# A change to a kernel

A Trainium2 kernel in raw Bass. Each change is traced through the code before it is run; then its result is given, and at the end why.

## The inputs

From the reference program:

~~~python
D_MODEL = 2048
BATCH = 1
SEQ = 512
DEPTH = 1
DEC_BATCH = 1
DEC_SEQ = 32
PAST_LEN = 256
CHUNK = 64
N_META = 16
MIX_WIDTH = D_MODEL
HEAD_DIM = 128
ATTN_WIDTH = MIX_WIDTH // 2
CONV_WIDTH = MIX_WIDTH - ATTN_WIDTH
N_HEADS = ATTN_WIDTH // HEAD_DIM
CONV_GROUP = 128
CONV_K = 3
D_FF = ((8 * D_MODEL // 3 + 255) // 256) * 256
IN_WIDTH = 3 * ATTN_WIDTH + 3 * CONV_WIDTH
SPLITS = [ATTN_WIDTH, 2 * ATTN_WIDTH, 3 * ATTN_WIDTH, 3 * ATTN_WIDTH + CONV_WIDTH, 3 * ATTN_WIDTH + 2 * CONV_WIDTH]
Q_BLOCK = 128
EPS = 1e-6
SB_SCALE = HEAD_DIM ** -0.5
kernel_name = "hymba_stickbreak_shortconv_stream_step"
_drawn_inputs = setup_inputs
def setup_inputs(seed: int = 0) -> dict:
    key = jax.random.key(seed)
    ks = jax.random.split(key, 20)
    f32 = jnp.float32
    def nrm(k, shape, scale):
        return jax.random.normal(k, shape, f32) * scale
    def gain(k, shape):
        return 1.0 + 0.05 * jax.random.normal(k, shape, f32)
    return {
        "x_prompt": nrm(ks[0], (BATCH, SEQ, D_MODEL), 1.0),
        "x_sample": nrm(ks[1], (DEC_BATCH, DEC_SEQ, D_MODEL), 1.0),
        "cache_k": nrm(ks[2], (DEPTH, DEC_BATCH, PAST_LEN, N_HEADS, HEAD_DIM), 1.0),
        "cache_v": nrm(ks[3], (DEPTH, DEC_BATCH, PAST_LEN, N_HEADS, HEAD_DIM), 1.0),
        "state_conv": nrm(ks[4], (DEPTH, DEC_BATCH, CONV_K - 1, CONV_WIDTH), 1.0),
        "meta": nrm(ks[5], (N_META, D_MODEL), 1.0),
        "w_in": nrm(ks[6], (DEPTH, D_MODEL, IN_WIDTH), D_MODEL ** -0.5),
        "w_out": nrm(ks[7], (DEPTH, MIX_WIDTH, D_MODEL), MIX_WIDTH ** -0.5),
        "conv_w": nrm(ks[8], (DEPTH, CONV_K, CONV_WIDTH), CONV_K ** -0.5),
        "g_pre_mix": gain(ks[9], (DEPTH, D_MODEL)),
        "g_post_mix": gain(ks[10], (DEPTH, D_MODEL)),
        "g_attn_out": gain(ks[11], (DEPTH, ATTN_WIDTH)),
        "g_conv_out": gain(ks[12], (DEPTH, CONV_WIDTH)),
        "g_pre_ffn": gain(ks[13], (DEPTH, D_MODEL)),
        "g_post_ffn": gain(ks[14], (DEPTH, D_MODEL)),
        "w_gate": nrm(ks[15], (DEPTH, D_MODEL, D_FF), D_MODEL ** -0.5),
        "w_up": nrm(ks[16], (DEPTH, D_MODEL, D_FF), D_MODEL ** -0.5),
        "w_down": nrm(ks[17], (DEPTH, D_FF, D_MODEL), D_FF ** -0.5),
    }
def setup_inputs(seed=0):
    import zlib
    import numpy as np
    out = dict(_drawn_inputs(seed))
    spreads = {}
    factors = {}
    for name, (base, spread) in spreads.items():
        noise = np.random.default_rng([zlib.crc32(name.encode()), seed]).standard_normal(out[name].shape)
        drawn = base * np.exp(spread * noise) if base else spread * noise
        out[name] = __import__('jax').numpy.asarray(drawn.astype(out[name].dtype))
    for name, factor in factors.items():
        out[name] = (out[name] * factor).astype(out[name].dtype)
    return out
~~~

## The kernel

This version passes the check below. Parts that the changes do not touch are left out, as marked.

~~~python
from contextlib import ExitStack
import concourse.bass as bass
from concourse import mybir
F32 = mybir.dt.float32
F32R = mybir.dt.float32r
ALU = mybir.AluOpType
ACT = mybir.ActivationFunctionType
P = 128
EPS = 1e-6
def build_layer(nc, x_prompt, x_sample, cache_k, cache_v, state_conv, meta, w_in, w_out, conv_w,
                g_pre_mix, g_post_mix, g_attn_out, g_conv_out, g_pre_ffn, g_post_ffn,
                w_gate, w_up, w_down,
                y_prompt, y_sample, new_k_prompt, new_v_prompt, new_conv_prompt,
                new_k_sample, new_v_sample, new_conv_sample, h_scratch):
    D = x_prompt.shape[2]
    SEQ = x_prompt.shape[1]
    NMETA = meta.shape[0]
    TP = NMETA + SEQ
    TS = x_sample.shape[1]
    T = TP + TS
    HALF = T // 2
    LATE = slice(NMETA, T)
    LHALF = (T - NMETA) // 2
    KC = D // P
    HEADS = cache_k.shape[3]
    GROUPS = conv_w.shape[2] // P
    PAST = cache_k.shape[2]
    DFF = w_gate.shape[2]
    TAIL = TP % P
    MAIN = TP - TAIL
    QB = MAIN // P
    SCALE = float(P) ** -0.5
    assert ((T - NMETA) % 4, QB, TAIL, TS, PAST, HEADS, GROUPS) == (0, 4, 16, 32, 2 * P, 8, 8)
    TK = 8
    LEAD = 3
    SLOTS = 4
    PAIR_T = 12
    IN_T = PAIR_T * (HEADS + GROUPS) // 2
    OUT_T = 2 * KC
    FB = 4
    NFB = DFF // P // FB
    FF_T = FB * 4 + KC // 2
    FF_CH = 2 * FB + KC
    CH_OUT = IN_T // 2
    CH_FF = CH_OUT + KC
    T_OUT = IN_T
    T_FF = IN_T + OUT_T
    B1, B3 = 512, 512 + 384
    B2 = 1024
    BT = B2 + 256
    BC = BT + QB * TAIL
    BTT = BC + 2 * TS
# ... lines 53 to 58 stand in the diff
    C_PREFFN, C_POSTFFN = 88, 104
    NCOL = 120
    with ExitStack() as ctx:
        def sb(name, shape, dt=F32):
            return ctx.enter_context(nc.sbuf_tensor(name, shape, dt))
        def sem(name):
            return ctx.enter_context(nc.semaphore(name))
        act_hi = sb("act_hi", [P, KC, T], F32R)
        act_lo = sb("act_lo", [P, KC, T], F32R)
# ... lines 68 to 77 left out
        buf_e = sb("buf_e", [P, T])
        ff_hi = sb("ff_hi", [P, FB, T], F32R)
        ff_lo = sb("ff_lo", [P, FB, T], F32R)
        ident = sb("ident", [P, P])
        neg1_r = sb("neg1", [P, P], F32R)
        neg1 = neg1_r[:, :].bitcast(F32)
        cols = sb("cols", [P, NCOL])
        eps = sb("eps", [P, 1])
        sq_sums = sb("sq_sums", [P, 2, QB + 1])
# ... lines 87 to 113 left out
        end = D + 4 * T + P
        squares_out = misc[:, end:end + D].rearrange("p (s n) -> p s n", s=2)
        assert end + D <= at
        squares = [buf_e[:, LATE], w_raw[:, RAW:RAW + T - NMETA]]
        y_tok = w_raw[:, 0:4 * (QB + 1) * P].rearrange("p (s j f) -> p s j f", s=4, j=5)
        ps = ctx.enter_context(nc.psum_tensor("ps", [P, 8, 512], F32))
        acc = [ps[:, 2 * s:2 * s + 2, 0:HALF] for s in range(2)]
        acc_late = [ps[:, 2 * s:2 * s + 2, 0:LHALF] for s in range(2)]
        def x_bank(c, j):
            n = P if j < QB else TAIL + TS
# ... lines 124 to 130 stand in the diff
        cols_turned = sem("cols_turned")
        cols_ready = sem("cols_ready")
        x_turned = sem("x_turned")
# ... lines 134 to 137 left out
        x_squared = sem("x_squared")
        x_summed = sem("x_summed")
        diag_ready = sem("diag_ready")
# ... lines 141 to 143 left out
        ms_ready = sem("ms_ready")
# ... lines 145 to 148 left out
        lo_ready = sem("lo_ready")
        first_used = sem("first_used")
        chunk_done = sem("chunk_done")
        chunk_copied = sem("chunk_copied")
# ... lines 153 to 161 left out
        ends_copied = sem("ends_copied")
# ... lines 163 to 181 left out
        n2_log = sem("n2_log")
# ... lines 183 to 197 left out
        f_split = sem("f_split")
# ... lines 199 to 208 left out
        def tile_no(phase, k):
            per, r, first = phase
# ... lines 211 to 213 left out
        def loads_of(phase, k):
            per, r, first = phase
            return r * (per // 2) + (first + k) // 2 + 1
        def tile_used(phase, k):
            per, r, first = phase
# ... lines 219 to 241 left out
        def round_weights(phase, k):
            t = tile_no(phase, k)
            nc.scalar.wait_ge(w_loaded[k % 2], 16 * loads_of(phase, k))
            if not known(t) or t >= SLOTS:
                nc.scalar.wait_ge(*tile_used(phase, k - SLOTS))
            nc.scalar.copy(w_hi[:, k % SLOTS, :], raw_slot(k)).then_inc(hi_ready, 1)
        def rest_of_weights(phase, k):
            t = tile_no(phase, k)
            nc.vector.wait_ge(hi_ready, t + 1)
            nc.vector.tensor_tensor(w_lo[:, k % SLOTS, :], raw_slot(k),
                                    w_hi[:, k % SLOTS, :].bitcast(F32),
                                    ALU.subtract).then_inc(lo_ready, 1)
        def multiply(slot, nk, width, col, x_hi, x_lo, x_at, out, ks, first, last):
            half = out.shape[2]
            token = T - 2 * half
            hi = w_hi[:, slot, :].rearrange("p (k n) -> p k n", k=nk)
            lo = w_lo[:, slot, :].rearrange("p (k n) -> p k n", k=nk)
            for k in ks:
                for w, x, begins, ends in ((hi, x_hi, first and k == 0, False), (hi, x_lo, False, False),
                                           (lo, x_hi, False, last and k == nk - 1)):
                    for h in range(2):
                        mm = nc.tensor.matmul(out[:, h, :], w[:, k, col:col + width],
                                              x[:, x_at + k, token + h * half:token + (h + 1) * half],
                                              start=begins, stop=ends)
            return mm
# ... lines 267 to 271 left out
        AW = HEADS * P
        h_scr = h_scratch
        @block.sync
# ... lines 275 to 281 stand in the diff
                    sp.dma_start(x_tok[j][:, f], xp[j * P - NMETA:(j + 1) * P - NMETA, f])\
                      .then_inc(x_loaded[j][h], 16)
                sp.dma_start(x_tok[QB][0:TAIL, f], xp[SEQ - TAIL:SEQ, f]).then_inc(x_loaded[QB][h], 16)
                sp.dma_start(x_tok[QB][TAIL:TAIL + TS, f], x_sample[0][:, f]).then_inc(x_loaded[QB][h], 16)
            def load(phase, k, src):
                t = tile_no(phase, k)
                if not known(t) or t >= 2:
                    sp.wait_ge(lo_ready, t - 1)
                dst = raw_slot(k).rearrange("p (k n) -> p k n", k=src.shape[-2])
                sp.dma_start(dst, src).then_inc(w_loaded[k % 2], 16)
            def load_pair(p, bases):
                phase = (PAIR_T, p, 0)
                q = 2 * (p if bases[0] < 3 * AW else p - HEADS // 2)
                for k in range(PAIR_T):
                    u, c, half = k // 6, k % 6 // 2, k % 2
                    load(phase, k, w_in_v[:, TK * half:TK * (half + 1), :]
# ... lines 298 to 300 left out
            CONV_COLS = (3 * AW, 3 * AW + GROUPS * P, 3 * AW + 2 * GROUPS * P)
            phase0 = (PAIR_T, 0, 0)
            def load_first(k):
# ... lines 304 to 312 stand in the diff
                sp.wait_ge(h_left, c + 1)
                sp.wait_ge(h_right, c + 1)
                sp.dma_start(h_scr[:, c, :], h_ring[:, c % 4, :]).then_inc(h_stored[c % 4], 16)
            for k in range(4, PAIR_T):
                load_first(k)
            with sp.Fori(0, HEADS // 2 - 1) as r:
# ... lines 319 to 328 left out
            sp.wait_ge(mixed, HEADS + GROUPS)
            sp.wait_ge(conv_stored, 32)
            sp.wait_ge(k_stored, 48 * HEADS)
            for j in range(2):
                sp.wait_ge(v_stored[j], 48 * HEADS // 2)
# ... lines 334 to 338 left out
            with sp.Fori(0, NFB) as b:
                phase = (FF_T, b, T_FF)
# ... lines 341 to 355 left out
        def _(pe):
# ... lines 357 to 359 left out
            def chunk(phase, k, no, points, x_wait=None):
                if not known(no) or no >= 2:
                    pe.wait_ge(chunk_copied, no - 1)
                out = (acc if phase[0] == PAIR_T else acc_late)[(k // 2) % 2]
                for half in range(2):
                    pe.wait_ge(lo_ready, tile_no(phase, k + half) + 1)
                    for part in range(2):
                        for kk in halves_of_tile[part]:
                            if x_wait is not None:
                                pe.wait_ge(*x_wait(TK * half + kk))
                            mm = multiply((k + half) % SLOTS, TK, P, 0, *acts, TK * half, out, [kk],
                                          half == 0, half == 1)
                        if part == 0:
                            points[2 * half]()
                    mm.then_inc((first_used, chunk_done)[half], 1)
                    points[2 * half + 1]()
# ... lines 376 to 380 left out
            for c in range(KC + 2):
                if c < KC:
                    if c >= 3:
                        pe.wait_ge(h_left, c - 2)
                        pe.wait_ge(h_right, c - 2)
# ... lines 386 to 393 stand in the diff
                if c >= 2:
                    k = c - 2
                    if k % TK == 0:
                        pe.wait_ge(lo_ready, k // TK + 1)
                    pe.wait_ge(x_ready, k + 1)
                    mm = multiply(k // TK, TK, P, 0, act_hi, act_lo, k // TK * TK, acc[0], [k % TK],
                                  k < TK, k >= TK)
                    if k % TK == TK - 1:
# ... lines 402 to 414 stand in the diff
                    if part:
                        pe.wait_ge(sq_made, KC * r)
                    for h, bank in enumerate((bank_a, bank_b)):
                        mm = nc.tensor.matmul(bank[:, 0:LHALF], neg1[:, :], x[:, h * LHALF:(h + 1) * LHALF],
                                              start=part == 0, stop=part == 1)
                mm.then_inc(ms_ready, 1)
            def into(out, w, x, start=False):
                return nc.tensor.matmul(out, w, x, start=start, stop=True, skip_group_check=True)
            def scores(a):
                pe.wait_ge(chunk_copied, 3 * a + 3)
# ... lines 425 to 441 left out
            def exponents(a):
# ... lines 443 to 454 left out
                for j in range(1, QB):
                    n = MAIN - j * P
                    for i in range(j):
                        end = key_block_at[i] % 512 + MAIN - i * P
# ... lines 459 to 488 left out
            def norm_ends(n, bank=None):
                if bank is None:
                    pe.wait_ge(n1_log, n + 1)
                    bank = bank_d
                into(bank[:, 256:256 + T - MAIN], neg1[:, :], buf_e[:, MAIN:T], start=True)\
                    .then_inc(n2_ready, 1)
            def turn_cache(i, *bank_free):
                pe.wait_ge(kc_loaded, 16 * (i + 1))
                pe.wait_ge(*bank_free)
                for j in range(2):
                    mm = turn(bank_d[:, j * P:(j + 1) * P], kc_tok[:, j, :], P)
                mm.then_inc(kc_turned, 1)
            def turn_main(src, done, copied, bank_free):
                pe.wait_ge(*copied)
                pe.wait_ge(*bank_free)
                for j in range(QB):
                    mm = turn(bank_d[:, j * P:(j + 1) * P], src[:, j * P:(j + 1) * P], P)
                mm.then_inc(done, 1)
            def turn_ends(i):
                pe.wait_ge(k_copied, i + 1)
                for j, src in enumerate((vT, kT)):
                    turn(bank_d[0:TAIL, j * P:(j + 1) * P], src[:, MAIN:TP], P)
                    mm = turn(bank_d[0:TS, (2 + j) * P:(3 + j) * P], src[:, TP:T], P)
                mm.then_inc(ends_turned, 1)
            def walk(p, u, i, at_point, begin=0):
                for c in range(begin, 3):
                    points = [at_point.get(4 * c + m, lambda: None) for m in range(1, 5)]
                    chunk((PAIR_T, p, 0), 6 * u + 2 * c, 3 * i + c, points)
            def head(p, u, i, has_attention, has_norm):
                a, n = i - 1, i - 2
                def after_first_tile():
                    if has_attention:
# ... lines 521 to 538 stand in the diff
                    at_point[9] = lambda: attend(a, (u + 1) % 2, (v_copied, i + 1))
# ... lines 540 to 546 stand in the diff
                if first_pair and u == 0:
                    def after_first_tile():
                        scores(last)
                        norm_main(last - 1, ends_copied, HEADS)
                    at_point = {1: lambda: turn_ends(last), 2: after_first_tile,
                                4: lambda: norm_ends(last - 1), 7: lambda: exponents(last),
                                9: lambda: attend(last, last % 2, (n2_log, last))}
                else:
                    at_point = {6: lambda: norm_main(i - 1, n2_log, i - 1), 8: lambda: norm_ends(i - 1)}
# ... lines 556 to 569 left out
            no_points = [lambda: None] * 4
            def last_norm_and_rows():
                norm_main(HEADS + GROUPS - 1, n2_log, HEADS + GROUPS - 1)
                norm_ends(HEADS + GROUPS - 1, bank_c)
                pe.wait_ge(u_ends, GROUPS)
# ... lines 575 to 607 stand in the diff
                    for o in range(2):
                        no = ch + 2 * FB + 2 * m + o
                        pe.wait_ge(chunk_copied, no - 1)
                        for kk in range(FB):
                            if m == 0 and o == 0:
                                pe.wait_ge(ff_ready, b * FB + kk + 1)
                            mm = multiply(k % SLOTS, FB, P, o * P, *hidden, 0, acc_late[o], [kk],
                                          True, True)
                        mm.then_inc(chunk_done, 1)
# ... lines 617 to 620 left out
            for c in range(KC):
# ... lines 622 to 625 left out
                for j in range(QB + 1):
                    n = P if j < QB else TS
                    at_t = NMETA + j * P
                    mm = turn(ps[0:n, 2 * s + j // 3, (j % 3) * P:(j % 3 + 1) * P],
                              resid[:, c, at_t:at_t + n], P)
                mm.then_inc(y_turned, 1)
        @block.scalar
        def _(act):
            A = nc.scalar.activation
# ... lines 635 to 643 left out
            def store_head(prompt, sample, i, src, done):
                act.dma_start(prompt[bass.ds(i, 1), 0:MAIN, :].rearrange("h (j p) d -> p (h j) d", p=P),
                              src[:, 0:QB, :]).then_inc(done, 16)
                act.dma_start(prompt[bass.ds(i, 1), MAIN:TP, :].rearrange("h p d -> p (h d)"),
                              src[0:TAIL, QB, :]).then_inc(done, 16)
# ... lines 649 to 655 stand in the diff
                    A(out.rearrange("p (h t) -> p h t", h=2), ps[:, 4:6, 0:LHALF], ACT.Ln,
                      scale=-1.0 / D, bias=eps[:, 0:1]).then_inc(ms_log, 1)
                else:
                    A(out[:, 0:MAIN], bank_a[:, 0:MAIN], ACT.Ln, scale=-1.0 / D, bias=eps[:, 0:1])
                    A(out[:, MAIN:T], bank_b[:, 0:T - MAIN], ACT.Ln, scale=-1.0 / D, bias=eps[:, 0:1])\
                        .then_inc(ms_log, 1)
                act.wait_ge(ms_log, r + 1)
                A(out, out, ACT.Exp, scale=-0.5).then_inc(rstd_ready, 1)
# ... lines 664 to 667 left out
            def norm_finish(n, bank=bank_d):
                act.wait_ge(n2_ready, n + 1)
                A(buf_e[:, MAIN:T], bank[:, 256:256 + T - MAIN], ACT.Ln, scale=-1.0 / P, bias=eps[:, 0:1])\
                    .then_inc(n2_log, 1)
                act.wait_ge(n2_log, n + 1)
                A(buf_e[:, :], buf_e[:, :], ACT.Exp, scale=-0.5).then_inc(norm_ready, 1)
# ... lines 674 to 681 left out
            def soft_finish(a):
                act.wait_ge(abs_ready, a + 1)
                A(soft, soft, ACT.Exp, scale=-1.0).then_inc(exp_ready, 1)
                act.wait_ge(exp_ready, a + 1)
                A(soft, soft, ACT.Ln, bias=1.0).then_inc(log_ready, 1)
            def softplus_high(a):
                act.wait_ge(sp_ready, a + 1)
                A(sp_hi, relu, ACT.Copy).then_inc(sp_hi_ready, 1)
# ... lines 690 to 694 left out
            def square_mix(src, n, ready):
# ... lines 696 to 698 left out
                A(buf_e[:, :], src, ACT.Square).then_inc(sq_ready, 1)
            def square_row(src, r, c, par):
# ... lines 701 to 705 left out
                A(out, src, ACT.Square).then_inc(sq_made, 1)
# ... lines 707 to 710 left out
                rows = rows.rearrange("a (g p) -> (a g) p", p=P)
                act.dma_start(col_rows[at_col:at_col + rows.shape[0], :], rows).then_inc(cols_loaded, 16)
# ... lines 713 to 728 stand in the diff
                    act.wait_ge(h_stored[c % 4], 16 * (c // 4))
                    act.wait_ge(x_ready, c - 3)
# ... lines 731 to 736 stand in the diff
                    copy_right(c + 1)
                if c == 0:
                    act.wait_ge(cols_ready, 1)
                act.wait_ge(h_left, c + 1)
# ... lines 741 to 753 stand in the diff
                            act.wait_ge(kc_turned, i)
                        load_cache(kc_v, i, kc_tok, kc_loaded)
                        if has_norm:
                            norm_log_main(n)
                        if has_attention:
                            soft_begin(a)
                    if s == 1:
                        if not has_attention:
                            make_rstd(0)
# ... lines 763 to 774 stand in the diff
                        if has_attention:
                            square_mix(buf_g[:, :], a, (o_copied, a + 1))
                            act.wait_ge(o_ready, i)
                        load_cache(vc_v, i, vc, vc_loaded)
# ... lines 779 to 784 stand in the diff
                            norm_log_main(last - 1)
# ... lines 786 to 797 stand in the diff
                            square_mix(buf_g[:, :], last, (o_copied, HEADS))
                        continue
                    if first_pair and s == 0:
                        norm_log_main(last)
                    if s == 1:
                        if first_pair:
# ... lines 804 to 811 left out
            with act.Fori(1, HEADS // 2) as p:
                for u in range(2):
                    head(p, u, 2 * p + u, True, True)
            for u in range(2):
                group(HEADS // 2, u, HEADS + u, first_pair=True)
# ... lines 817 to 838 stand in the diff
               .then_inc(conv_stored, 16)
            act.dma_start(new_conv_sample[0, 0].rearrange("a (g p) -> (a g) p", p=P),
                          rows[2 * GROUPS:4 * GROUPS, :]).then_inc(conv_stored, 16)
            def out_round(q, k_from):
                for k in range(4):
                    if k >= k_from:
                        round_weights((4, q, T_OUT), k + LEAD)
                    if k % 2:
                        c = 2 * q + k // 2
                        act.wait_ge(chunk_done, c + CH_OUT + 1)
                        square_row(acc_late[k // 2], 1, c, k // 2)
            act.wait_ge(mixed, end)
# ... lines 851 to 854 left out
            act.wait_ge(chunk_done, CH_FF)
            for c in range(KC):
                act.wait_ge(*h2_made(c))
# ... lines 858 to 871 stand in the diff
                        if first and f == 0:
                            act.wait_ge(gate_scaled, 1)
                        else:
                            act.wait_ge(chunk_copied, ch + 2 * f + 1)
                        A(buf_e[:, LATE], buf_g[:, LATE], ACT.Exp, scale=-1.0).then_inc(e_neg, 1)
                    if f < FB and k % 4 == 3:
                        act.wait_ge(chunk_copied, ch + 2 * f + 2)
                        nc.scalar.copy(ff_hi[:, f, LATE], buf_g[:, LATE]).then_inc(ff_hi_ready, 1)
                    if last and f >= FB:
                        for c in (2 * (k - 4 * FB), 2 * (k - 4 * FB) + 1):
                            act.wait_ge(chunk_copied, ch + 2 * FB + c + 1)
# ... lines 883 to 898 left out
        def _(dve):
            V = nc.vector
# ... lines 901 to 904 left out
            def copy_chunk(no, par, out, scale=None):
                dve.wait_ge(chunk_done, no + 1)
                if scale is None:
                    ins = V.tensor_tensor(in_halves(out[:, 0:T]), acc[par], in_halves(rstd[:, :]), ALU.mult)
                else:
                    ins = V.scalar_tensor_tensor(out=in_halves(out[:, 0:T]), in0=acc[par], scalar=scale,
# ... lines 911 to 923 left out
            def softplus(a):
                dve.wait_ge(log_ready, a + 1)
                V.tensor_tensor(relu, relu, soft, ALU.add).then_inc(sp_made, 1)
# ... lines 927 to 933 left out
            def conv(g):
                dve.wait_ge(u_ends, g + 1)
                taps = [column(g + C_CONVW + GROUPS * j) for j in range(3)]
                for j in range(3):
                    if j:
                        dve.wait_ge(conv_step, 4 * g + j)
                    for to, n, at_u in ((0, TP, 0), (TP, TS, TP + 2)):
                        x = uext[:, at_u + j:at_u + j + n]
                        if j == 0:
                            last = V.tensor_scalar(vT[:, to:to + n], x, taps[0], None, ALU.mult)
                        else:
                            last = V.scalar_tensor_tensor(out=vT[:, to:to + n], in0=x, scalar=taps[j],
                                                          in1=vT[:, to:to + n], op0=ALU.mult, op1=ALU.add)
                    last.then_inc(conv_step, 1)
                dve.wait_ge(conv_step, 4 * g + 3)
                V.tensor_tensor(vT[:, 0:T], vT[:, 0:T], qT[:, 0:T], ALU.mult).then_inc(conv_step, 1)
            def conv_input(no, par, g):
                dve.wait_ge(chunk_done, no + 1)
# ... lines 952 to 954 left out
                V.tensor_tensor(uext[:, 4 + TP:4 + T], acc[par][:, 1, TP - HALF:HALF], kT[:, TP:T],
                                ALU.mult).then_inc(chunk_copied, 1)
                state = cols[:, C_STATE:C_STATE + 2 * GROUPS].rearrange("p (a g) -> p a g", a=2)
                V.tensor_copy(uext[:, 2 + TP:4 + TP].unsqueeze(2), state[:, :, bass.ds(g, 1)])
                dve.wait_ge(chunk_copied, no + 1)
                V.tensor_copy(ulast[:, 0:2, bass.ds(g, 1)], uext[:, TP:2 + TP].unsqueeze(2))
                V.tensor_copy(ulast[:, 2:4, bass.ds(g, 1)], uext[:, 2 + T:4 + T].unsqueeze(2))\
                    .then_inc(u_ends, 1)
            V.memset(eps[:, :], EPS)
# ... lines 964 to 977 stand in the diff
                    copy_left(c + 1)
                dve.wait_ge(x_hi_ready, c + 1)
                V.scalar_tensor_tensor(out=act_lo[:, c, :], in0=h_ring[:, s, :], scalar=column(C_PREMIX + c),
                                       in1=act_hi[:, c, :].bitcast(F32), op0=ALU.mult,
# ... lines 982 to 1020 stand in the diff
                            dve.wait_ge(v_stored[u], 48 * p)
                        V.tensor_copy(vtok[:, u, 0:QB, :], bank_d.rearrange("p (j d) -> p j d", d=P))\
                            .then_inc(v_copied, 1)
                        if has_attention:
# ... lines 1025 to 1036 left out
            def group(p, u, i, first_pair=False):
                last, g, no = HEADS - 1, i - HEADS, 3 * i
                begins = first_pair and u == 0
                for s in range(6):
                    rest_of_weights((PAIR_T, p, 0), 6 * u + s + LEAD)
                    if s == 0:
                        if begins:
                            ends(last, last % 2)
                        else:
                            conv(g - 1)
                    if s == 1:
                        if not begins:
# ... lines 1049 to 1056 stand in the diff
                        softplus_rest(last)
                    if s == 3:
                        copy_chunk(no + 1, (3 * u + 1) % 2, kT)
                        dve.wait_ge(chunk_copied, no + 2)
                        V.tensor_tensor(kT[:, 0:T], kT[:, 0:T], rstd[:, :], ALU.mult).then_inc(c_scaled, 1)
# ... lines 1062 to 1073 left out
            for u in range(2):
                group(HEADS // 2, u, HEADS + u, first_pair=True)
            with dve.Fori(HEADS // 2 + 1, (HEADS + GROUPS) // 2) as p:
                for u in range(2):
                    group(p, u, 2 * p + u)
            def mix_rest(c):
# ... lines 1080 to 1093 stand in the diff
                for k in range(4):
                    if k >= k_from:
                        rest_of_weights((4, q, T_OUT), k + LEAD)
                    if k % 2:
# ... lines 1098 to 1100 left out
                        V.tensor_scalar(in_halves(out), acc_late[k // 2], column(c + C_POSTMIX), None,
                                        ALU.mult).then_inc(chunk_copied, 1)
# ... lines 1103 to 1111 left out
            for c in range(-2, KC):
                if c + 2 < KC:
                    V.tensor_tensor(wide_c[:, c + 2, LATE], wide_c[:, c + 2, LATE], rstd[:, LATE], ALU.mult)\
                        .then_inc(scaled, 1)
                if 0 <= c + 1 < KC and h2_adder(c + 1) == 0:
                    add_to_stream(c + 1, scaled, h2_ready)
                if c >= 0:
                    dve.wait_ge(f_hi, c + 1)
# ... lines 1120 to 1133 stand in the diff
                        if k % 4 == 1:
                            dve.wait_ge(chunk_done, ch + 2 * f + 1)
                            if first and f == 0:
                                V.tensor_copy(in_halves(wide_c[:, 0, LATE]), acc_late[0])\
                                    .then_inc(chunk_copied, 1)
                                dve.wait_ge(chunk_copied, ch + 1)
# ... lines 1140 to 1142 left out
                            else:
                                dve.wait_ge(ff_ready, b * FB + f)
                                V.tensor_tensor(in_halves(gate), acc_late[0], in_halves(one_over_rms),
                                                ALU.mult).then_inc(chunk_copied, 1)
                        step = b * 4 * FB + 4 * f
                        if k % 4 == 2:
                            dve.wait_ge(e_neg, b * FB + f + 1)
                            V.tensor_scalar(sigmoid, sigmoid, 1.0, None, ALU.add).then_inc(ff_step, 1)
# ... lines 1151 to 1153 left out
                            V.tensor_tensor(gate, gate, sigmoid, ALU.mult).then_inc(ff_step, 1)
# ... lines 1155 to 1164 left out
                    else:
                        for o in range(2):
# ... lines 1167 to 1169 left out
                            ins = V.tensor_copy(y, acc_late[o]) if first else V.tensor_tensor(y, acc_late[o], y, ALU.add)
# ... lines 1171 to 1183 left out
        def add_square(pool, r, c):
            total, square = buf_g[:, LATE], squares[c % 2]
            pool.wait_ge(sq_made, KC * (r - 1) + c + 1)
            if c == 0:
                ins = nc.gpsimd.tensor_copy(total, square)
            else:
                pool.wait_ge(sq_added, (KC - 1) * (r - 1) + c)
                ins = nc.gpsimd.tensor_tensor(total, total, square, ALU.add)
            ins.then_inc(sq_added, 1)
        @block.gpsimd
        def _(pool):
# ... lines 1195 to 1239 left out
def kernel(**inputs):
# ... lines 1241 to 1248 left out
    _, seq, d = inputs["x_prompt"].shape
    _, ts, _ = inputs["x_sample"].shape
    tp = inputs["meta"].shape[0] + seq
    depth, _, _, heads, hd = inputs["cache_k"].shape
# ... lines 1253 to 1261 left out
~~~

## The check

Each version is built for the chip and then run in the instruction-level simulator with its race detector on. The run must end, and the outputs must be finite and agree with the reference within bounds. A version can fail by a data race, a semaphore race, a deadlock, NaN or inf, wrong values, a read of memory that it has not written, or a refusal by the build. The simulator fills memory that was never written with NaN and refuses most reads of bytes that still belong to an earlier tile. The race detector takes semaphore waits and drains, with what follows from them, as order. Queue order serves between TensorE's matmuls and transposes, except in the row-tile case below; on another engine it does not order a compute instruction's write after an earlier compute instruction's read, whatever the distance. It also counts as data races, when nothing orders them, two engines on one PSUM bank and 32-partition quadrant, reads included; two matmuls from different row tiles of one tiling mode into one bank and quadrant; and two Pool instructions in which different Q7 cores both read or both write the same 16 partitions, the cores being counted from each operand's start partition. A wait on an engine's compute instruction covers its earlier compute instructions. Most reads of SBUF or PSUM bytes last written under another tensor's name are refused, padding included.

## Change 1, to the kernel above

~~~diff
--- before.py
+++ after.py
@@ -53,6 +53,7 @@
     BNN = BTT + TAIL
     ZW = BNN + TS
     key_block_at = [0, B1, B2, B3]
+    x_parts = [0, KC // 4, KC // 2, KC]
     C_STATE, C_CONVW = 0, 16
     C_PREMIX, C_POSTMIX = 40, 56
     C_ATTN, C_CONV = 72, 80
@@ -124,7 +125,7 @@
             return ps[:, 2 + 2 * (c % 3) + j // 3, (j % 3) * P:(j % 3) * P + n]
         bank_a, bank_b, bank_c, bank_d = (ps[:, 4 + j, :] for j in range(4))
         score_banks = [bank_a, bank_b, bank_c]
-        x_loaded = [[sem(f"x_loaded{j}_{h}") for h in range(2)] for j in range(QB + 1)]
+        x_loaded = [[sem(f"x_loaded{j}_{h}") for h in range(3)] for j in range(QB + 1)]
         cols_loaded = sem("cols_loaded")
         const_ready = sem("const_ready")
         pool_step = sem("pool_step")
@@ -275,7 +276,7 @@
         def _(sp):
             xp = x_prompt[0]
             def load_x(h):
-                f = slice(h * D // 2, (h + 1) * D // 2)
+                f = slice(x_parts[h] * P, x_parts[h + 1] * P)
                 sp.dma_start(x_tok[0][0:NMETA, f], meta[:, f]).then_inc(x_loaded[0][h], 16)
                 sp.dma_start(x_tok[0][NMETA:P, f], xp[0:P - NMETA, f]).then_inc(x_loaded[0][h], 16)
                 for j in range(1, QB):
@@ -304,9 +305,11 @@
                 u, c, half = k // 6, k % 6 // 2, k % 2
                 load(phase0, k, w_in_v[:, TK * half:TK * (half + 1),
                                        HEAD_COLS[c] + u * P:HEAD_COLS[c] + (u + 1) * P])
-            for h in range(2):
-                load_x(h)
-                load_first(h)
+            load_x(0)
+            load_first(0)
+            load_x(1)
+            load_x(2)
+            load_first(1)
             for c in range(KC):
                 if c in (8, 12):
                     load_first(c // 4)
@@ -386,8 +389,8 @@
                     if c == 2:
                         pe.wait_ge(cols_ready, 1)
                     for j in range(QB + 1):
-                        if c in (0, KC // 2):
-                            pe.wait_ge(x_loaded[j][c * 2 // KC], 32 if j in (0, QB) else 16)
+                        if c in x_parts:
+                            pe.wait_ge(x_loaded[j][x_parts.index(c)], 32 if j in (0, QB) else 16)
                         n = P if j < QB else TAIL + TS
                         mm = turn(x_bank(c, j), x_tok[j][0:n, c * P:(c + 1) * P], n)
                     mm.then_inc(x_turned, 1)
@@ -402,13 +405,14 @@
                         mm.then_inc((first_used, chunk_done)[k // TK], 1)
             pe.wait_ge(h_left, KC)
             pe.wait_ge(h_right, KC)
-            pe.wait_ge(diag_ready, 1)
-            for j in range(QB + 1):
-                n = P if j < QB else TAIL + TS
-                mm = nc.tensor.matmul((bank_a, bank_b)[j // 4][:, j % 4 * P:j % 4 * P + n], neg1[0:n, :],
-                                      buf_e[0:n, j * P:j * P + n], start=j % 4 == 0, stop=True,
-                                      skip_group_check=True)
-            mm.then_inc(ms_ready, 1)
+            def input_sums():
+                pe.wait_ge(diag_ready, 1)
+                for j in range(QB + 1):
+                    n = P if j < QB else TAIL + TS
+                    mm = nc.tensor.matmul((bank_a, bank_b)[j // 4][:, j % 4 * P:j % 4 * P + n], neg1[0:n, :],
+                                          buf_e[0:n, j * P:j * P + n], start=j % 4 == 0, stop=True,
+                                          skip_group_check=True)
+                mm.then_inc(ms_ready, 1)
             def row_sums(r):
                 pe.wait_ge(sq_added, (KC - 1) * r)
                 for part, x in enumerate((buf_g[:, LATE], squares[(KC - 1) % 2])):
@@ -521,18 +525,20 @@
                         scores(a)
                     if has_norm:
                         norm_main(n, ends_copied, i)
-                def after_v():
-                    if has_norm:
-                        norm_ends(n)
-                        pe.wait_ge(n2_log, n + 1)
-                    turn_cache(i, *((ends_copied, i) if has_attention else (cols_ready, 1)))
+                def after_half_of_k():
+                    if not has_attention:
+                        input_sums()
+                    turn_cache(i, *((n2_log, n + 1) if has_norm else (ends_copied, i) if has_attention
+                                    else (cols_ready, 1)))
                 at_point = {
                     2: after_first_tile,
-                    4: after_v,
+                    5: after_half_of_k,
                     6: lambda: turn_main(vT, v_turned, (chunk_copied, 3 * i + 1), (kc_copied, i + 1)),
                     11: lambda: turn_main(kT, k_turned, (chunk_copied, 3 * i + 2),
                                           (o_copied, i) if has_attention else (v_copied, i + 1)),
                 }
+                if has_norm:
+                    at_point[4] = lambda: norm_ends(n)
                 if has_attention:
                     at_point[1] = lambda: turn_ends(a)
                     at_point[7] = lambda: exponents(a)
@@ -540,7 +546,6 @@
                 if not known(i) or i > 0:
                     walk(p, u, i, at_point)
                 else:
-                    after_v()
                     walk(p, u, i, at_point, begin=1)
             def group(p, u, i, first_pair=False):
                 last = HEADS - 1
@@ -575,33 +580,36 @@
                 turn(bank_a[0:4 * GROUPS, 0:P], ulast_f, P).then_inc(ulast_turned, 1)
             def mix_chunk(c):
                 return mix_split[c // TK], c % TK + 1
-            for c in range(2):
-                chunk((4, 0, T_OUT), 2 * c, CH_OUT + c,
-                      [lambda: None, last_norm_and_rows] + no_points[2:] if c == 0 else no_points,
-                      mix_chunk if c == 0 else None)
+            def two_chunks(tile0, x_wait, lag, between):
+                for c in range(KC + lag):
+                    for j, k in ((0, c), (1, c - lag)):
+                        if not 0 <= k < KC:
+                            continue
+                        if k % TK == 0:
+                            pe.wait_ge(lo_ready, tile0 + 2 * j + k // TK + 1)
+                        if j == 0:
+                            pe.wait_ge(*x_wait(c))
+                        mm = multiply(2 * j + k // TK, TK, P, 0, act_hi, act_lo, k // TK * TK, acc_late[j],
+                                      [k % TK], k < TK, k >= TK)
+                        if k % TK == TK - 1:
+                            mm.then_inc((first_used, chunk_done)[k // TK], 1)
+                    if c in between:
+                        between[c]()
+            pe.wait_ge(chunk_copied, CH_OUT)
+            two_chunks(T_OUT, mix_chunk, 2, {4: last_norm_and_rows})
             with pe.Fori(1, KC // 2) as q:
                 for c in range(2):
                     chunk((4, q, T_OUT), 2 * c, 2 * q + CH_OUT + c, no_points)
             row_sums(1)
-            def first_pair():
-                pe.wait_ge(chunk_copied, CH_FF)
-                for c in range(KC):
-                    if c % TK == 0:
-                        pe.wait_ge(lo_ready, T_FF + 3 + c // TK)
-                    pe.wait_ge(f_split, c + 1)
-                    for j in range(2):
-                        mm = multiply(2 * j + c // TK, TK, P, 0, act_hi, act_lo, c // TK * TK, acc_late[j],
-                                      [c % TK], c < TK, c >= TK)
-                        if c % TK == TK - 1:
-                            mm.then_inc((first_used, chunk_done)[c // TK], 1)
-                row_sums(2)
             def ffn_block(b, first):
                 phase = (FF_T, b, T_FF)
                 ch = b * FF_CH + CH_FF
                 if first:
-                    first_pair()
+                    pe.wait_ge(chunk_copied, CH_FF)
+                    two_chunks(T_FF, lambda c: (f_split, c + 1), 1, {})
                 for j in range(2 if first else 0, 2 * FB):
-                    chunk(phase, 2 * j, ch + j, no_points)
+                    chunk(phase, 2 * j, ch + j,
+                          [lambda: row_sums(2)] + no_points[1:] if first and j == 2 else no_points)
                 for m in range(KC // 2):
                     k = 4 * FB + m
                     pe.wait_ge(lo_ready, tile_no(phase, k) + 1)
@@ -649,7 +657,8 @@
                 act.dma_start(sample[bass.ds(i, 1), :, :].rearrange("h p d -> p (h d)"),
                               src[0:TS, QB + 1, :]).then_inc(done, 16)
             def make_rstd(r):
-                A(sq_sums[:, 1, r:r + 1], eps[:, 0:1], ACT.Ln)
+                if r:
+                    A(sq_sums[:, 1, r:r + 1], eps[:, 0:1], ACT.Ln)
                 act.wait_ge(ms_ready, r + 1)
                 out = rstd[:, LATE if r else slice(0, T)]
                 if r:
@@ -713,16 +722,14 @@
             def square_x(h, j):
                 n = P if j < QB else TAIL + TS
                 k = (QB + 1) * h + j
-                act.wait_ge(x_loaded[j][h], 32 if j in (0, QB) else 16)
+                for part in ((0, 1), (2,))[h]:
+                    act.wait_ge(x_loaded[j][part], 32 if j in (0, QB) else 16)
                 if k >= 2:
                     act.wait_ge(x_squared, k - 1)
                 A(squares_out[0:n, k % 2, :],
                   x_tok[j][0:n, h * D // 2:(h + 1) * D // 2], ACT.Square,
                   accum_out=sq_sums[0:n, h, j:j + 1]).then_inc(x_squared, 1)
             act.wait_ge(const_ready, 4)
-            for j in range(QB + 1):
-                square_x(0, j)
-            round_weights((PAIR_T, 0, 0), 0)
             def copy_right(c):
                 act.wait_ge(x_turned, c + 1)
                 if c >= 4:
@@ -731,6 +738,7 @@
                 A(h_ring[:, c % 4, 3 * P:T], ps[:, 3 + 2 * (c % 3), 0:T - 3 * P], ACT.Copy)\
                     .then_inc(h_right, 1)
             copy_right(0)
+            round_weights((PAIR_T, 0, 0), 0)
             for c in range(KC):
                 s = c % 4
                 if c + 1 < KC:
@@ -741,13 +749,19 @@
                 act.wait_ge(h_right, c + 1)
                 A(act_hi[:, c, :], h_ring[:, s, :], ACT.Copy, scale=cols[:, C_PREMIX + c:C_PREMIX + c + 1])\
                     .then_inc(x_hi_ready, 1)
-                if 1 <= c <= QB + 1:
-                    square_x(1, c - 1)
+                if c % 2:
+                    square_x(c // 2 // (QB + 1), c // 2 % (QB + 1))
                 if c in (6, 12):
                     round_weights((PAIR_T, 0, 0), c // 6)
+            for j in range(KC // 2 - QB - 1, QB + 1):
+                square_x(1, j)
             def head(p, u, i, has_attention, has_norm):
                 a, n = i - 1, i - 2
                 for s in range(6):
+                    if s == 1 and has_attention:
+                        soft_finish(a)
+                    if s == 2 and has_attention:
+                        softplus_high(a)
                     round_weights((PAIR_T, p, 0), 6 * u + s + LEAD)
                     if s == 0:
                         if has_attention:
@@ -763,12 +777,9 @@
                         if has_norm:
                             norm_finish(n)
                         if has_attention:
-                            soft_finish(a)
                             act.wait_ge(ends_copied, a + 1)
                             store_head(kp, ks, a, ktok, k_stored)
                             store_head(vp, vs, a, vtok[:, (u + 1) % 2], v_stored[(u + 1) % 2])
-                    if s == 2 and has_attention:
-                        softplus_high(a)
                     if s == 3 and has_attention:
                         weights_of(a)
                     if s == 4:
@@ -779,6 +790,10 @@
             def group(p, u, i, first_pair=False):
                 last = HEADS - 1
                 for s in range(6):
+                    if s == 1 and first_pair and u == 0:
+                        soft_finish(last)
+                    if s == 2 and first_pair and u == 0:
+                        softplus_high(last)
                     round_weights((PAIR_T, p, 0), 6 * u + s + LEAD)
                     if first_pair and u == 0:
                         if s == 0:
@@ -786,12 +801,9 @@
                             soft_begin(last)
                         if s == 1:
                             norm_finish(last - 1)
-                            soft_finish(last)
                             act.wait_ge(ends_copied, HEADS)
                             store_head(kp, ks, last, ktok, k_stored)
                             store_head(vp, vs, last, vtok[:, last % 2], v_stored[last % 2])
-                        if s == 2:
-                            softplus_high(last)
                         if s == 3:
                             weights_of(last)
                         if s == 4:
@@ -817,22 +829,23 @@
             with act.Fori(HEADS // 2 + 1, (HEADS + GROUPS) // 2) as p:
                 for u in range(2):
                     group(p, u, 2 * p + u)
+            end = HEADS + GROUPS
             def mix_high(c):
+                act.wait_ge((first_used, chunk_done)[c // TK], 3 * end)
                 act.wait_ge(mixed, c + 1)
                 nc.scalar.copy(act_hi[:, c, LATE], wide_c[:, c, LATE]).then_inc(mix_hi, 1)
-            end = HEADS + GROUPS
-            act.wait_ge(chunk_done, 3 * end)
-            for c in range(6):
+            for c in range(TK):
                 mix_high(c)
             round_weights((4, 0, T_OUT), LEAD)
+            for c in range(TK, 10):
+                mix_high(c)
             square_mix(vT[:, 0:T], end - 1, (conv_step, 4 * GROUPS))
-            for c in range(6, 12):
+            for c in range(10, KC - 1):
                 mix_high(c)
             norm_log_main(end - 1)
             norm_finish(end - 1, bank_c)
             round_weights((4, 0, T_OUT), LEAD + 1)
-            for c in range(12, KC):
-                mix_high(c)
+            mix_high(KC - 1)
             act.wait_ge(ulast_copied, 1)
             rows = relu[0:4 * GROUPS, 0:P]
             act.dma_start(new_conv_prompt[0, 0].rearrange("a (g p) -> (a g) p", p=P), rows[0:2 * GROUPS, :])\
@@ -858,14 +871,14 @@
                 A(act_hi[:, c, LATE], resid[:, c, LATE], ACT.Copy,
                   scale=cols[:, c + C_PREFFN:c + C_PREFFN + 1]).then_inc(f_hi, 1)
                 square_row(resid[:, c, LATE], 2, c, c % 2)
-                if c == 3:
-                    round_weights((FF_T, 0, T_FF), LEAD)
+                if c in (3, 11, 15):
+                    round_weights((FF_T, 0, T_FF), LEAD + (3, 11, 15).index(c))
             make_rstd(2)
             def ffn_block(b, first, last):
                 phase = (FF_T, b, T_FF)
                 ch = b * FF_CH + CH_FF
                 for k in range(FF_T):
-                    if not (first and k == 0) and not (last and k + LEAD >= FF_T):
+                    if not (first and k < 3) and not (last and k + LEAD >= FF_T):
                         round_weights(phase, k + LEAD)
                     f = k // 4
                     if f < FB and k % 4 == 1:
@@ -964,14 +977,14 @@
             V.memset(sq_sums[:, :, :], 0.0).then_inc(const_ready, 1)
             dve.wait_ge(cols_turned, 1)
             V.tensor_copy(cols[:, :], bank_d[:, 0:NCOL]).then_inc(cols_ready, 1)
-            rest_of_weights((PAIR_T, 0, 0), 0)
-            dve.wait_ge(cols_ready, 1)
             def copy_left(c):
                 dve.wait_ge(x_turned, c + 1)
                 if c >= 4:
                     dve.wait_ge(h_stored[c % 4], 16 * (c // 4))
                 V.tensor_copy(h_ring[:, c % 4, 0:3 * P], ps[:, 2 + 2 * (c % 3), 0:3 * P]).then_inc(h_left, 1)
             copy_left(0)
+            rest_of_weights((PAIR_T, 0, 0), 0)
+            dve.wait_ge(cols_ready, 1)
             for c in range(KC):
                 s = c % 4
                 if c + 1 < KC:
@@ -982,39 +995,41 @@
                                        op1=ALU.subtract).then_inc(x_ready, 1)
                 if c in (6, 12):
                     rest_of_weights((PAIR_T, 0, 0), c // 6)
-                if c == 10:
-                    dve.wait_ge(x_squared, 2 * (QB + 1))
-                    V.tensor_tensor(sq_sums[:, 0, :], sq_sums[:, 0, :], sq_sums[:, 1, :], ALU.add)\
-                        .then_inc(x_summed, 1)
-                    dve.wait_ge(x_summed, 1)
-                    for j in range(QB + 1):
-                        n = P if j < QB else TAIL + TS
-                        ins = V.tensor_scalar(buf_e[0:n, j * P:j * P + n], ident[0:n, 0:n],
-                                              sq_sums[0:n, 0, j:j + 1], None, ALU.mult)
-                    ins.then_inc(diag_ready, 1)
             dve.wait_ge(h_right, KC)
             dve.wait_ge(h_left, KC)
             V.memset(bank_c[:, BTT - B2:ZW - B2], 0.0).then_inc(bank_c_clear, 1)
             for j in range(4):
                 dve.wait_ge(h_stored[j], 16 * (KC // 4))
             V.memset(uext[:, 0:2], 0.0)
+            def diagonals():
+                dve.wait_ge(x_squared, 2 * (QB + 1))
+                V.tensor_tensor(sq_sums[:, 0, :], sq_sums[:, 0, :], sq_sums[:, 1, :], ALU.add)\
+                    .then_inc(x_summed, 1)
+                dve.wait_ge(x_summed, 1)
+                for j in range(QB + 1):
+                    n = P if j < QB else TAIL + TS
+                    ins = V.tensor_scalar(buf_e[0:n, j * P:j * P + n], ident[0:n, 0:n],
+                                          sq_sums[0:n, 0, j:j + 1], None, ALU.mult)
+                ins.then_inc(diag_ready, 1)
             def head(p, u, i, has_attention, has_norm):
                 a, n = i - 1, i - 2
                 no = 3 * i
                 for s in range(6):
                     rest_of_weights((PAIR_T, p, 0), 6 * u + s + LEAD)
+                    if s == 0 and not has_attention:
+                        diagonals()
                     if s == 0 and has_attention:
                         ends(a, (u + 1) % 2)
                     if s == 1:
                         if not has_attention:
                             dve.wait_ge(rstd_ready, 1)
                         copy_chunk(no, (3 * u) % 2, vT)
+                        if has_attention:
+                            softplus(a)
                         dve.wait_ge(kc_turned, i + 1)
                         V.tensor_copy(kcT, bank_d[:, 0:2 * P]).then_inc(kc_copied, 1)
                         if has_norm:
                             mix(n, buf_g[:, :], n + C_ATTN)
-                        if has_attention:
-                            softplus(a)
                     if s == 2:
                         dve.wait_ge(v_turned, i + 1)
                         if has_norm:
@@ -1049,8 +1064,8 @@
                             dve.wait_ge(conv_step, 4 * g)
                         copy_chunk(no, (3 * u) % 2, qT)
                         if begins:
+                            softplus(last)
                             mix(last - 1, buf_g[:, :], C_ATTN + last - 1)
-                            softplus(last)
                         elif first_pair:
                             mix(last, buf_g[:, :], C_ATTN + last)
                     if s == 2 and begins:
@@ -1080,14 +1095,13 @@
                 dve.wait_ge(mix_hi, c + 1)
                 V.tensor_tensor(act_lo[:, c, LATE], wide_c[:, c, LATE], act_hi[:, c, LATE].bitcast(F32),
                                 ALU.subtract).then_inc(mix_split[1], 1)
+            conv(GROUPS - 1)
             rest_of_weights((4, 0, T_OUT), LEAD)
-            conv(GROUPS - 1)
-            for c in range(TK, 12):
+            for c in range(TK, KC - 1):
                 mix_rest(c)
             rest_of_weights((4, 0, T_OUT), LEAD + 1)
             mix(HEADS + GROUPS - 1, vT[:, 0:T], C_CONV + GROUPS - 1)
-            for c in range(12, KC):
-                mix_rest(c)
+            mix_rest(KC - 1)
             dve.wait_ge(ulast_turned, 1)
             V.tensor_copy(relu[0:4 * GROUPS, 0:P], bank_a[0:4 * GROUPS, 0:P]).then_inc(ulast_copied, 1)
             def out_round(q, k_from):
@@ -1120,14 +1134,14 @@
                     V.scalar_tensor_tensor(out=act_lo[:, c, LATE], in0=resid[:, c, LATE],
                                            scalar=column(c + C_PREFFN), in1=act_hi[:, c, LATE].bitcast(F32),
                                            op0=ALU.mult, op1=ALU.subtract).then_inc(f_split, 1)
-                if c == 4:
-                    rest_of_weights((FF_T, 0, T_FF), LEAD)
+                if c in (4, 12, 15):
+                    rest_of_weights((FF_T, 0, T_FF), LEAD + (4, 12, 15).index(c))
             gate, sigmoid, one_over_rms = buf_g[:, LATE], buf_e[:, LATE], rstd[:, LATE]
             def ffn_block(b, first, last):
                 phase = (FF_T, b, T_FF)
                 ch = b * FF_CH + CH_FF
                 for k in range(FF_T):
-                    if not (first and k == 0) and not (last and k + LEAD >= FF_T):
+                    if not (first and k < 3) and not (last and k + LEAD >= FF_T):
                         rest_of_weights(phase, k + LEAD)
                     f = k // 4
                     if f < FB:
~~~

### Trace

1. The hunks in order:
- `x_parts = [0, 4, 8, 16]`; `x_loaded` grows from 2 to 3 semaphores per token tile (10 to 15); `load_x` slices by part.
- Sync queue order: `load_x(0)`, `load_first(0)`, `load_x(1)`, `load_x(2)`, `load_first(1)`.
- PE waits on `x_loaded` at c = 0, 4, 8; `input_sums` (banks a, b) moves into head 0.
- PE head: `turn_cache` (bank d) moves to point 5, `norm_ends` stays at 4.
- PE: `two_chunks` for the first output and FFN pairs; `row_sums(2)` moves into chunk 2.
- ACT: no dummy `Ln` for r = 0; `square_x` spread out; `soft_finish` and `softplus_high` precede the rounding; `mix_high` waits per half; FFN rounding for k = 4, 5 moves earlier.
- DVE: weight rest 0 moved, `diagonals` moved to head 0, `softplus` moved up, output order and FFN rest moved.

2. Do the three x parts cover every reader? Columns are 0:512, 512:1024, 1024:2048. `x_parts.index(c)` gives 0, 1, 2 at c = 0, 4, 8; 16 is never reached. `square_x(0, j)` reads columns 0:1024 and waits parts 0 and 1; `square_x(1, j)` waits part 2. Tiles 0 and QB get two DMAs per part, hence 32. Five more semaphores stay small against the Trainium skill's 256 per core.

3. Are all ten squares made? With `if c % 2`, c = 1, 3, ..., 9 give (0, 0..4); c = 11, 13, 15 give (1, 0..2); the tail `range(8 - 4 - 1, 5)` gives (1, 3), (1, 4). k runs 0 to 9 in order, and slot k % 2 is protected by `x_squared >= k - 1`. `copy_right(0)` needs only x tile c = 0, which PE turns after part 0. No wait points back at ACT.

4. The removed DVE block carried `x_squared >= 10`. What now runs without it? `h_ring` copies, `act_lo` and `w_lo` writes, the `bank_c` memset and `V.memset(uext[:, 0:2], 0.0)`. The last three squares (k = 7, 8, 9) are not covered by `h_right = 16` or `x_hi_ready = 16`. `squares_out` is `misc[:, 4416:6464]`; the placement of `uext`, `kc_tok` and `x_tok` is left out, so an overlap cannot be shown. The memset waits for `h_stored`, which concerns the ring. The next DVE writes follow `diagonals`, which waits `x_squared` 10. This stays an open risk without a printed fault.

5. Head 0 start, could it lock? PE `walk(begin=1)` runs chunk 1 in `acc[1]`, banks 2 and 3, with `h_left` and `h_right` at 16. Tile 2 is ready from c = 12. Point 5 waits `diag_ready`; DVE reaches it after rest(3), which needs ACT round(3), issued first in head 0 after the squares. `input_sums` increments `ms_ready`; ACT reaches `make_rstd(0)` after round(4), whose slot 0 was used in the prologue. DVE rest(4) precedes its `rstd_ready` wait. Then `turn_cache` gives `kc_turned`, DVE copies, and point 6 gets `chunk_copied` 1 and `kc_copied` 1. The circle is broken. Banks 4, 5 and 7 do not hold the open group in 2 and 3.

6. Bank d with a norm, head i = 2: was the `ends_copied` wait lost from `turn_cache`? `norm_main(n, ends_copied, i)` at point 2 is handed that pair, and PE does not rewrite the ends before point 5. Point 4 issues `norm_ends` to bank d; point 5 waits `n2_log >= n + 1`, which ACT raises on the read itself. ACT gets there after round(4), needing only tile 0 of chunk 0. For i = 1 the wait is `ends_copied` 1. Closed.

7. Soft path: in s = 1, ACT does `soft_finish(a)` before round(s = 1). DVE rest(s = 1) now waits for it, so could `abs_ready` come from DVE after that rest? DVE s = 1 prints copy, `softplus`, kcT, `mix`; none raises it, and `softplus` itself needs `log_ready`. The producer of `abs_ready` is left out. `softplus_high` before round(s = 2) needs `sp_ready`; DVE `softplus` is in s = 1, ahead of rest(s = 2), and needs chunk 3i, whose tiles are ready. No printed loop arises. `softplus` ahead of kcT uses relu and soft under `log_ready`; kcT keeps `kc_turned`, which PE issues after the preceding scores.

8. Output phase. CH_OUT = 48, T_OUT = 96. `mix_high(0..7)` waits `first_used >= 48`: the 48th first half is then done, and it alone reads `acts` 0..7. For c >= 8 the wait is `chunk_done >= 48`. `act_lo` writers wait `mix_hi`, so they inherit this. PE waits `chunk_copied` 48, freeing both accumulators.

9. `two_chunks` lag 2: c = 0 takes k = 0 of chunk 0 (tile 96, `lo_ready` 97); c = 2 adds chunk 1 (tile 98, 99); c = 8 tile 97; c = 10 tile 99 needs `lo_ready` 100, DVE's rest(LEAD). `first_used` rises at c = 7 and 9, `chunk_done` at 15 and 17, chunk order preserved. Both groups sit in separate banks (0, 1 and 2, 3). At c = 4 the last norm waits ACT `square_mix`, preceded only by round(3) and `mix_high(8, 9)`; `conv(7)` is now first on DVE. Round(4) needs tile 96 used at c = 7, after c = 4. Then DVE rest(4), `mix(15)`, `mixed` 16, ACT `mix_high(15)`, DVE `mix_rest(15)`, PE c = 15. `mix_high(14)` needs only `mixed` 15, and `mix(15)` alone is left at the end. It drains.

10. FFN start, lag 1. Tiles T_FF + 0..2 were prepared at the end of the output phase; tile 3 is made at ACT c = 3 and DVE c = 4, needed at PE c = 9. ACT c = 11 rounds k = 4 after tile 0's first use, PE c = 7 (`f_split` 8). ACT c = 15 rounds k = 5, which needs chunk 0 done at PE c = 15 and `f_split` 16; ACT's `f_hi` 16 precedes that round, and DVE's last split precedes its rest at c = 15. No cycle.

11. `row_sums(2)` in chunk 2: that chunk waits `chunk_copied` CH_FF + 1, from DVE's raw `tensor_copy` into `wide_c`, which needs no rstd. Tile 4 is ready from DVE c = 12. `ms_ready` 3 then lets ACT make rstd, then `gate_scaled`. The writes to buf_g and buf_e come after that chain, so the PE read of `buf_g` is safe. Skipping k < 3 omits exactly k + LEAD = 3, 4, 5 on both engines.

12. The removed dummy `Ln` wrote only a scratch cell of `sq_sums`, which the later `diagonals` would have raced with; r = 1, 2 come long after it. Operands keep their engines and memories.

13. Weighing: no step yields a certain fault. The riskiest access is the reuse of `misc` while the last squares run, mostly closed by `dve.wait_ge(x_squared, 2 * (QB + 1))` at the top of head 0; the unseen placement leaves some race risk. The forecast is a pass.

Verdict before the run: it passes the check (chance of passing: 74 in 100).

### Result

The version passed the check.

## Why change 1 passed

A near version failed with a data race:

~~~text
RaceCondition: Single-core race (core 0)
READ(sq_sums) without proper synchronization with prior op WRITE(sq_sums) which is Activation instruction #57, but this READ is only synchronized with Activation instructions through #54.
Prior Instruction I-6920 : ACT Activation out=[dt.float32@sq_sums_set+5:[[10, 128], [1, 1]]] in=[dt.float32@eps_set:[[1, 128], [1, 1]], 0, 1, 0] func=ActivationFunctionType.Ln 
Current Instruction I-8145 : DVE TensorTensor wait:S[x_squared]>=10 out=[dt.float32@sq_sums_set:[[10, 128], [1, 5]]] in=[dt.float32@sq_sums_set:[[10, 128], [1, 5]], dt.float32@sq_sums_set+5:[[10, 128], [1, 5]]] op=AluOpType.add  update:S[x_summed]++1
~~~

From that version to this one:

~~~diff
--- before.py
+++ after.py
@@ -658,5 +658,6 @@
                               src[0:TS, QB + 1, :]).then_inc(done, 16)
             def make_rstd(r):
-                A(sq_sums[:, 1, r:r + 1], eps[:, 0:1], ACT.Ln)
+                if r:
+                    A(sq_sums[:, 1, r:r + 1], eps[:, 0:1], ACT.Ln)
                 act.wait_ge(ms_ready, r + 1)
                 out = rstd[:, LATE if r else slice(0, T)]
~~~

The fragile point is `sq_sums[:, 1, 0:1]`, the second-half sum of squares of token tile 0. `diagonals` now reads `sq_sums[:, 1, :]` in DVE's head 0, after `dve.wait_ge(x_squared, 2 * (QB + 1))`, which is 10, and after the `hi_ready` wait of the `rest_of_weights` before it. Neither wait reaches past ACT's first weight rounding of head 0, which precedes the Ln.

In the near version `make_rstd(0)` began with `A(sq_sums[:, 1, r:r + 1], eps[:, 0:1], ACT.Ln)`, ahead of its `ms_ready` wait. The message names this pair: the READ is synchronized only through Activation #54, the Ln is #57, and I-8145 reads the cell. The Ln could put ln(1e-6) in the sum before DVE adds it.

The guard `if r:` removes that write at r = 0. For r = 1, 2 and 3 the cells 1, 2 and 3 are overwritten only after ACT has passed `act.wait_ge(ms_ready, r + 1)` at r = 0. PE raises that after `diag_ready`, and DVE raises `diag_ready` after its read.

Before the change, the Ln stood in the passing kernel. There DVE read at c == 10, and ACT's `copy_right(15)` waited `x_ready` 12, raised by DVE at c = 11, so the read came first.

The rule, that engines are ordered only by semaphores, is in the Trainium skill's architecture page; the check takes semaphore waits and drains, with what follows from them, as order. The near version on a chip was not run.

The trace in hindsight. Step 12 decided it: it said that `diagonals` "would have raced with" the removed Ln.

Step 12, "wrote only a scratch cell", is false: `sq_sums[:, 1, 0:1]` holds a live sum. It also gave no line for r = 1 and 2; the `ms_ready` wait at r = 0 is that line.

Step 4, "The next DVE writes follow `diagonals`", is false: `rest_of_weights` stands before it and writes `w_lo`.

Step 9, "preceded only by round(3) and `mix_high(8, 9)`", is false: `mix_high(0)` to `mix_high(7)` come before too.

Step 6, "needing only tile 0 of chunk 0", is false: `soft_finish(a)` now stands before that round on ACT, so its `abs_ready` wait must pass first.

Steps 4, 7 and 11 rested on left-out lines. The pass settles for the simulator step 4's doubt over `misc` and step 7's over `abs_ready`. Step 13 ranked `misc` above `sq_sums`.

To carry over. When a reader of a small buffer is moved later, list every other engine's write to each of its cells, throwaway outputs included, and find the wait that now orders each against the read.
